# A change to a kernel

A Trainium2 kernel in raw Bass. Each change is traced through the code before it is run; then its result is given, and at the end why.

## The inputs

From the reference program:

~~~python
D_MODEL = 1024
BATCH = 1
SEQ = 256
DEPTH = 1
DEC_BATCH = 8
DEC_SEQ = 8
PAST_LEN = 2048
PAGE_SIZE = 128
MIX_WIDTH = D_MODEL
POOL_WIDTH = MIX_WIDTH // 2
GMLP_WIDTH = MIX_WIDTH - POOL_WIDTH
POOL_WINDOWS = (2, 4, 8, 16)
N_POOL_GROUPS = len(POOL_WINDOWS)
POOL_GROUP = POOL_WIDTH // N_POOL_GROUPS
POOL_HIST = max(POOL_WINDOWS) - 1
CHUNK = 128
N_GMLP_HEADS = 4
GMLP_HEAD = GMLP_WIDTH // N_GMLP_HEADS
IN_WIDTH = POOL_WIDTH + 2 * GMLP_WIDTH
N_EXPERT_GROUPS = 4
EXPERTS_PER_GROUP = 8
N_EXPERTS = N_EXPERT_GROUPS * EXPERTS_PER_GROUP
TOP_K_INNER = 2
D_EXPERT = D_MODEL // 2
PLE_DIM = 256
EPS = 1e-6
kernel_name = 'hybrid_pool_gmlp_hmoe_decode_step'
_drawn_inputs = setup_inputs
def setup_inputs(seed: int = 0) -> dict:
    key = jax.random.key(seed)
    ks = jax.random.split(key, 32)
    f = jnp.float32
    nrm = lambda k, shape, s: jax.random.normal(k, shape, f) * s
    gain = lambda k, shape: 1.0 + 0.05 * jax.random.normal(k, shape, f)
    return {
        'x_prompt': nrm(ks[0], (BATCH, SEQ, D_MODEL), 1.0),
        'x_sample': nrm(ks[1], (DEC_BATCH, DEC_SEQ, D_MODEL), 1.0),
        'state_pool': nrm(ks[2], (DEPTH, DEC_BATCH, POOL_HIST, POOL_WIDTH), 0.5),
        'p_prompt': nrm(ks[3], (DEPTH, BATCH, SEQ, PLE_DIM), 1.0),
        'p_sample': nrm(ks[4], (DEPTH, DEC_BATCH, DEC_SEQ, PLE_DIM), 1.0),
        'g_mix': gain(ks[5], (DEPTH, D_MODEL)),
        'w_in': nrm(ks[6], (DEPTH, D_MODEL, IN_WIDTH), D_MODEL ** -0.5),
        'w_pool': nrm(ks[7], (DEPTH, N_POOL_GROUPS, POOL_GROUP, POOL_GROUP), POOL_GROUP ** -0.5),
        'pool_scale': gain(ks[8], (DEPTH, POOL_WIDTH)),
        'g_v': gain(ks[9], (DEPTH, GMLP_WIDTH)),
        'b_v': nrm(ks[10], (DEPTH, GMLP_WIDTH), 0.02),
        'w_spatial': nrm(ks[11], (DEPTH, N_GMLP_HEADS, CHUNK, CHUNK), CHUNK ** -0.5),
        'b_spatial': gain(ks[12], (DEPTH, N_GMLP_HEADS, CHUNK)),
        'w_out': nrm(ks[13], (DEPTH, MIX_WIDTH, D_MODEL), MIX_WIDTH ** -0.5),
        'g_ffn': gain(ks[14], (DEPTH, D_MODEL)),
        'w_rg': nrm(ks[15], (DEPTH, D_MODEL, N_EXPERT_GROUPS), D_MODEL ** -0.5),
        'b_rg': nrm(ks[16], (DEPTH, N_EXPERT_GROUPS), 0.01),
        'w_re': nrm(ks[17], (DEPTH, D_MODEL, N_EXPERTS), D_MODEL ** -0.5),
        'b_re': nrm(ks[18], (DEPTH, N_EXPERTS), 0.01),
        'w_eg': nrm(ks[19], (DEPTH, N_EXPERTS, D_MODEL, D_EXPERT), D_MODEL ** -0.5),
        'w_eu': nrm(ks[20], (DEPTH, N_EXPERTS, D_MODEL, D_EXPERT), D_MODEL ** -0.5),
        'w_ed': nrm(ks[21], (DEPTH, N_EXPERTS, D_EXPERT, D_MODEL), D_EXPERT ** -0.5),
        'w_ple': nrm(ks[22], (DEPTH, PLE_DIM, D_MODEL), PLE_DIM ** -0.5),
        'g_ple': gain(ks[23], (DEPTH, D_MODEL)),
        'w_ple_gate': nrm(ks[24], (DEPTH, D_MODEL, D_MODEL), D_MODEL ** -0.5),
        'g_final': gain(ks[25], (D_MODEL,)),
    }
def setup_inputs(seed=0):
    import zlib
    import numpy as np
    out = dict(_drawn_inputs(seed))
    spreads = {}
    factors = {'b_v': 2.726, 'b_rg': 4.766, 'b_re': 5.126, 'g_ple': 7.73}
    for name, (base, spread) in spreads.items():
        noise = np.random.default_rng([zlib.crc32(name.encode()), seed]).standard_normal(out[name].shape)
        drawn = base * np.exp(spread * noise) if base else spread * noise
        out[name] = __import__('jax').numpy.asarray(drawn.astype(out[name].dtype))
    for name, factor in factors.items():
        out[name] = (out[name] * factor).astype(out[name].dtype)
    return out
~~~

## The kernel

This version passes the check below. Parts that the changes do not touch are left out, as marked.

~~~python
from contextlib import ExitStack
import numpy as np
import concourse.bass as bass
from concourse import mybir
from concourse.alu_op_type import AluOpType as ALU
ACT = mybir.ActivationFunctionType
AX = mybir.AxisListType
F32 = mybir.dt.float32
F32R = mybir.dt.float32r
BF16 = mybir.dt.bfloat16
I32 = mybir.dt.int32
U32 = mybir.dt.uint32
P = 128
D = 1024
KC = D // P
SEQ, DEC_B, DEC_L = 256, 8, 8
NS = DEC_B * DEC_L
NT = SEQ + NS
TILES = 3
ROWS = [P, P, NS]
W = 512
# ... lines 22 to 26 left out
NE = 32
# ... lines 28 to 30 left out
SLOTS = 48
PASSES = -(-NT // SLOTS)
HALF = 64
SPREAD = 3
ODD_END = HALF + SLOTS
PAIRS = NE // 2
RING = 6
BLOCK = 512
MBLOCKS = 8
UBLOCKS = 4
SPLITS = (4, 3)
# ... lines 42 to 44 left out
ROUNDS = PAIRS + 1
HI_RING = 4
NOWHERE = 4096.0
EMPTY = 1024
def need(eng, sem, value):
    if not (isinstance(value, int) and value <= 0):
# ... lines 51 to 58 left out
def build(nc, x_prompt, x_sample, state_pool, p_prompt, p_sample, g_mix, w_in, w_pool, pool_scale,
# ... lines 60 to 62 left out
    ctx = ExitStack()
    with ctx:
        ctx.enter_context(nc.allow_non_contiguous_dma(reason="small transposed weights"))
        def sem(name):
            return ctx.enter_context(nc.semaphore(name))
        hn_rows = nc.dram_tensor("hn_rows", (NT, D), F32, kind="Internal").ap()
        moe_rows, more_rows = (nc.dram_tensor(name, (2 * NT, D), F32, kind="Internal").ap()
# ... lines 70 to 76 left out
        w_out_v = w_out[0].rearrange("(k p) n -> p k n", p=P)
        w_gate_v = w_ple_gate[0].rearrange("(p k) n -> p (k n)", k=KC)
        def sb(name, shape, dt=F32, stack=ctx):
            return stack.enter_context(nc.sbuf_tensor(name, shape, dt))
        with ExitStack() as whole:
            ring = sb("ring", [P, RING, MBLOCKS * BLOCK], stack=whole)
# ... lines 83 to 89 stand in the diff
        stat = sb("stat", [P, 16, TILES])
        cw = sb("cw", [P, 2, TILES])
        g_cols = sb("g_cols", [P, 3, KC])
        place = sb("place", [P, TILES, NE])
        tok = sb("tok", [P, TILES, 3], BF16)
        e_row = sb("e_row", [P, NE])
        e_pair = sb("e_pair", [P, PAIRS])
        row_in = sb("row_in", [P, PAIRS + 1], I32)
        row_out = sb("row_out", [P, 2, PAIRS + 1], I32)
        cur = sb("cur", [P, 3], I32)
        most = sb("most", [P, 1], I32)
        spare = sb("spare", [1, 2])
        with ExitStack() as mixer:
            def sa(name, shape, dt=F32):
                return sb(name, shape, dt, mixer)
            perm = sa("perm", [P, TILES, KC, P])
            nT = sa("nT", [P, KC, TILES * P])
            mixT = sa("mixT", [P, KC, NT])
            vt = sa("vt", [P, TILES, W])
            g_row = sa("g_row", [P, D])
# ... lines 110 to 116 left out
        with ExitStack() as experts:
            hi_all = sb("hi", [P, HI_RING // 2 * sum(SPLITS) * BLOCK], F32R, experts)
            with ExitStack() as whole:
                second = sb("second", [P, MBLOCKS * BLOCK], F32, whole)
            second_low = sb("second_low", [P, MBLOCKS * BLOCK], F32R, experts)
            xr = sb("xr", [P, KC, 2, 2, HALF], F32R, experts)
            xz = sb("xz", [P, 2, P], F32, experts)
            h32 = sb("h32", [P, 4, P], F32, experts)
            hr = sb("hr", [P, 4, 2, HALF], F32R, experts)
            gu = sb("gu", [P, 2, 4, P], F32, experts)
            sg = sb("sg", [P, 4, SLOTS], F32, experts)
            yo = sb("yo", [P, D], F32, experts)
            comb = sb("comb", [P, NT], F32, experts)
        win = win_all[:, 0:2 * NG * EXT].rearrange("p (a g n) -> p a g n", a=2, g=NG)
# ... lines 131 to 137 stand in the diff
        def raw(n, u):
            off = (u % 2) * UBLOCKS * BLOCK
            return (second[:, :] if in_second(n, u) else ring[:, u // 2, :])[:, off:off + UBLOCKS * BLOCK]
        def lo(n, u):
            off = (u % 2) * UBLOCKS * BLOCK
            return (second_low[:, :] if in_second(n, u) else ring_low[:, u // 2, :])[:, off:off + split(u)]
        low_ones = win_all[:, 1024:1024 + P].bitcast(BF16).rearrange("p (a q) -> p a q", a=2)
        p_tok = mixT[:, 0:3, 0:PLE]
        pT = ple[:, 2, D - 2 * TILES * P:D].rearrange("p (k t) -> p k t", k=2)
        small_w = ring[:, 5, 0:2 * D]
        gv_row, bv_row = ring[:, 5, 2 * D:2 * D + W], ring[:, 5, 2 * D + W:3 * D]
# ... lines 149 to 158 left out
        bsp = ring[:, 5, 3 * D:3 * D + NG * P].rearrange("p (h t) -> p h t", h=NG)
        late_row = perm[:, TILES - 1].rearrange("p a b -> p (a b)")
        root_row = late_row[:, 0:NT]
        diag = late_row[:, NT:NT + TILES * P].rearrange("p (t q) -> p t q", t=TILES)
        ones = late_row[:, NT + TILES * P:NT + (TILES + 1) * P]
        g_mix_col, g_ffn_col, g_ple_col = (g_cols[:, n, :] for n in range(3))
        h_half = xg[0:NS, 0:BLOCK]
# ... lines 166 to 171 left out
        junk = win[:, :, :, :].rearrange("p a g n -> p (a g n)")[:, 0:TILES * D].rearrange(
# ... lines 173 to 178 left out
        sig = (mixT_flat[:, 0:D], win_flat[:, 0:D], mixT_flat[:, D:2 * D])
# ... lines 180 to 190 left out
        def take(n, parts=P):
# ... lines 192 to 194 left out
            return win_flat[0:parts, a:a + n]
# ... lines 196 to 200 left out
        top_u, g_u = take_t(8).bitcast(U32), take_t(8).bitcast(U32)
# ... lines 202 to 205 left out
        r_a, r_b = (em.rearrange("p t e -> p (t e)")[:, n * PAIRS:(n + 1) * PAIRS] for n in range(2))
        taken[0] += taken[0] % 2
        before, ones_b = low_ones[:, 0, :], low_ones[:, 1, :]
        tok_f = cols[:, 68:68 + 2 * TILES].rearrange("p (t c) -> p t c", t=TILES)
        ps = ctx.enter_context(nc.psum_tensor("ps", [P, 8, 512], F32))
        p_gu, p_t, p_y, p_x = ps[:, 0:2, :], ps[:, 2, :], ps[:, 3:5, :], ps[:, 5:7, :]
        p_last = p_x
        IDX, FIRST_IDX, LOGITS, LOGIT_ROWS, PLACES = 7, 4, 6, 7, 5
        p_t = p_t[:, 0:2 * 4 * SLOTS].rearrange("p (g j s) -> p g j s", g=2, j=4)
# ... lines 215 to 239 left out
        pT_s, pT_f, ple_s, ple_f = sem("p_transposed"), sem("pT_copied"), sem("ple_done"), sem("ple_copied")
# ... lines 241 to 254 left out
        iota_s, sel_r, idx_s, rows_r, most_r = (sem(n) for n in (
            "slot_numbers", "selection_ready", "slots_picked", "slot_rows_ready", "most_ready"))
        pads, turns = sem("pads_zeroed"), sem("pool_turns")
        pass_done, scattered = sem("pass_done"), sem("all_scattered")
        hi_ready, lo_ready, unit_done = sem("hi_ready"), sem("lo_ready"), sem("unit_done")
        gu_copied, t_done, silu_done, h_step, hr_ready = (sem(n) for n in (
            "gate_up_copied", "gate_up_transposed", "silu_done", "hidden_step", "hidden_ready"))
        y_copied, y_added = sem("y_copied"), sem("y_added")
# ... lines 263 to 268 stand in the diff
            "rows_zeroed", "weights_placed", "weights_turned", "weights_copied"))
        half_y, half_a, mixed_s = sem("half_y_copied"), sem("half_y_added"), sem("last_pair_mixed")
        passes_s, more_in, more_s, more_w = (sem(n) for n in (
            "passes_done", "more_rows_in", "more_rows_added", "last_weights_again"))
        turn_again, gain_again, more_c = sem("turned_again"), sem("gained_again"), sem("more_chain")
        moe_in = [[sem(f"moe_in{t}_{c}") for c in range(2)] for t in range(TILES)]
        gate_in, gl_in, gc_in = sem("gate_in"), sem("last_gain_in"), sem("gate_gain_in")
# ... lines 276 to 280 left out
        def load_busiest(eng):
            eng.wait_ge(most_r, 1)
            return eng.value_load(most[0:1, 0:1], min_val=0, max_val=NT)
        def over_pass(eng, one_pass, before_more, after_more):
            busiest = one_pass(0)
            with eng.If(busiest > SLOTS):
                before_more()
                with eng.Fori(1, PASSES) as q:
                    with eng.If(busiest > q * SLOTS):
                        one_pass(q)
                after_more()
        def over_rounds(eng, q, step):
            step(q * ROUNDS, 0, q, True, False)
            if isinstance(q, int):
                step(q * ROUNDS + 1, 1, q, False, False)
            with eng.Fori(2 if isinstance(q, int) else 1, PAIRS) as i:
                step(q * ROUNDS + i, i, q, False, False)
            busiest = load_busiest(eng) if isinstance(q, int) else None
            step(q * ROUNDS + PAIRS, PAIRS, q, False, True)
# ... lines 300 to 302 left out
        def scattered_by(q, m):
            return (m if isinstance(q, int) else m - 1) * 16
        def has(u, first, last):
            down_b = u // 2 == 2
            return down_b if last else not (first and down_b)
        def counted(u, first, last):
            return {(True, False, 3): 3, (False, True, 4): 5, (False, True, 5): 7}.get((first, last, u), 1)
        def wait_for_buffer(eng, n, u, last, size):
            if last:
                before = u + (UNITS - 1 - u) // size * size
                eng.wait_ge(unit_done, (n - 1) * UNITS + before + 1)
            elif not (isinstance(n, int) and n * UNITS + u < size):
                eng.wait_ge(unit_done, n * UNITS + u - size + 1)
        @block.sync
        def _(sp):
# ... lines 318 to 332 left out
            sp.dma_start(w_ple_sb[:, :, :], w_ple[0].rearrange("(p k) n -> p k n", k=2)).then_inc(ple_in, 16)
# ... lines 334 to 346 left out
            def load_slots(n, i, slots, last=False):
                for slot in slots:
                    sp.wait_ge(unit_done, (n - 1) * UNITS + 2 * slot + 2)
                    kind, of_b = ((0, 0), (1, 0), (2, -1), (0, 1), (1, 1), (2, 0))[slot]
                    src = expert_w[kind][bass.ds(i * 2 + of_b, 1), :, :].rearrange("o p n -> (o p) n")
                    if last:
                        cut = UBLOCKS * BLOCK
                        sp.dma_start(ring[:, slot, 0:cut], src[:, 0:cut]).then_inc(raw_in[slot], 16)
                        sp.dma_start(ring[:, slot, cut:], src[:, cut:]).then_inc(last_in, 16)
                    else:
                        sp.dma_start(ring[:, slot, :], src).then_inc(raw_in[slot], 16)
# ... lines 358 to 366 left out
            def store_hn(t):
                sp.wait_ge(normed, t + 1)
                sp.dma_start(hn_rows[t * P:t * P + ROWS[t], :], hn_row[t]).then_inc(hn_out, 16)
            def first_pair():
                for slot, tenant, count, kind, e in ((1, v_s, TILES, 1, 0), (0, a_s, NG, 0, 0),
# ... lines 372 to 375 left out
                    if slot == 0:
                        store_mixer()
                        sp.wait_ge(const_s, 3)
                        for rows in (moe_rows, more_rows):
                            sp.dma_start(rows.rearrange("(j p) d -> p j d", p=P),
                                         xg[:, :].unsqueeze(1).to_broadcast([P, 2 * NT // P, D])).then_inc(zeroed, 16)
# ... lines 382 to 386 left out
            def one_pass(q):
                n = q * ROUNDS
                if isinstance(q, int):
# ... lines 390 to 399 left out
                with sp.Fori(2 if isinstance(q, int) else 1, PAIRS - 1) as i:
                    load_slots(n + i, i, (3, 4, 5))
                    load_slots(n + i + 1, i + 1, (0, 1, 2))
                load_slots(n + PAIRS - 1, PAIRS - 1, (3, 4, 5))
                busiest = load_busiest(sp) if isinstance(q, int) else None
                load_slots(n + PAIRS, PAIRS, (2,), last=True)
                if isinstance(q, int):
                    sp.wait_ge(unit_done, UNITS * (PAIRS - 1) + 4)
                    for e in range(2):
                        sp.wait_ge(y_scat[e], 16 * (PAIRS - 1))
# ... lines 410 to 416 left out
            def load_gate(s, done):
                sp.wait_ge(unit_done, UNITS * (PAIRS - 1) + 2 * (3 + s) + 2)
                sp.dma_start(ring[:, 3 + s, :], w_gate_v[:, 4 * D * s:4 * D * (s + 1)]).then_inc(done, 16)
            def load_gain(done):
                sp.wait_ge(unit_done, UNITS * PAIRS)
                sp.dma_start(ring[:, 5, 0:D], g_final.rearrange("(o d) -> o d", o=1).partition_broadcast(P).rearrange(
                    "q o d -> q (o d)")).then_inc(done, 16)
            def load_rows(rows, t, done):
                r = ROWS[t]
                for c in range(2):
                    sp.dma_start(ring[0:r, c, t * D:(t + 1) * D],
                                 rows[c * NT + t * P:c * NT + t * P + r, :]).then_inc(done[c], 16)
# ... lines 429 to 445 left out
            for half in range(2):
                cut = slice(half * BLOCK, (half + 1) * BLOCK)
                sp.wait_ge(y_s, TILES + half)
                sp.dma_start(y_rows[LAST_ORDER[-1]][:, cut], ple[:, LAST_ORDER[-1], cut]).then_inc(out_s, 16)
# ... lines 450 to 454 left out
        def _(pool):
# ... lines 456 to 465 left out
            for base in (0, -HALF):
                link(nc.gpsimd.affine_select(out=fold[:, :], in_=fold[:, :], compare_op=ALU.not_equal,
                                             fill=1.0, base=base, pattern=[[-1, SLOTS]],
                                             channel_multiplier=1))
            link(nc.gpsimd.memset(xg[:, :], 0.0))
            link(nc.gpsimd.iota(e_row[:, :], [[1, NE]], base=0, channel_multiplier=0,
                                allow_small_or_imprecise_dtypes=True))
            for e in range(2):
                link(nc.gpsimd.iota(e_pair[e * HALF:(e + 1) * HALF, :], [[2, PAIRS]], base=e, channel_multiplier=0,
# ... lines 475 to 495 left out
            def slot_numbers():
                nc.gpsimd.iota(slot_no[:, 0:SLOTS], [[1, SLOTS // SPREAD], [SLOTS // SPREAD, SPREAD]], base=0,
                               channel_multiplier=0, allow_small_or_imprecise_dtypes=True)
                nc.gpsimd.memset(slot_no[:, SLOTS:HALF], -NOWHERE).then_inc(iota_s, 1)
            def gather(x, i, q):
                need(pool, x_done, x)
                pool.sem_inc(turns, 1)
                nc.gpsimd.tensor_copy(cur[:, 0:1], row_in[:, bass.ds(i, 1)]).then_inc(cur_in, 1)
                pool.wait_ge(cur_in, q * PAIRS + i)
                pool.sem_inc(turns, 1)
# ... lines 506 to 513 stand in the diff
                copies = 2 * (m if isinstance(q, int) else m - 1)
                for e in range(2):
                    mine = slice(e * HALF, e * HALF + SLOTS)
                    need(pool, y_scat[e], scattered_by(q, m))
                    pool.sem_inc(turns, 1)
                    nc.gpsimd.tensor_copy(cur[0:SLOTS, 1 + e:2 + e],
                                          row_out[0:SLOTS, e, bass.ds(i, 1)]).then_inc(cur_out, 1)
# ... lines 521 to 523 left out
                    nc.gpsimd.indirect_dma_start(
                        rows, bass.IndirectOffsetOnAxis(cur[0:SLOTS, 1 + e:2 + e].bitcast(U32), 0), yo[mine, :], None,
                        bounds_check=2 * NT - 1, oob_is_err=False).then_inc(y_scat[e], 16)
            def step(n, i, q, first, last):
                if first:
                    pool.wait_ge(rows_r, 2 * q + 2)
# ... lines 530 to 532 left out
                if not first and not (last and isinstance(q, int)):
                    scatter(q, q * PAIRS + i - 1, i - 1)
# ... lines 535 to 539 left out
            def one_pass(q):
                if isinstance(q, int):
# ... lines 542 to 552 left out
                pool.wait_ge(rows_r, 2 * q + 1)
                pool.sem_inc(turns, 1)
                gather_rows()
                if isinstance(q, int):
                    zero(xr[:, :, :, :, SLOTS:HALF].bitcast(F32), xz[:, :, SLOTS:P],
                         h32[:, :, SLOTS:P], hr[:, :, :, SLOTS:HALF].bitcast(F32))
                busiest = over_rounds(pool, q, step)
                for e in range(2):
                    pool.wait_ge(y_scat[e], (q + 1) * (16 * PAIRS) - 16)
# ... lines 562 to 569 left out
        def _(pe):
            mm = nc.tensor.matmul
# ... lines 572 to 580 left out
            def keep_warm(n, bank):
                for _ in range(n):
                    mm(ps[:, bank, :], ident[:, :], ident[:, :].unsqueeze(1).to_broadcast([P, BLOCK // P, P]),
# ... lines 584 to 592 left out
            def v_product(t, r):
                pe.wait_ge(nT_f, t + 1)
                for k in range(KC):
                    if t == 0 and k % (KC // 2) == 0:
                        pe.wait_ge(wv_in[k // (KC // 2)], 16)
                    for half in range(2 if t == TILES - 1 else 1):
                        cols_v = slice(half * W // 2, half * W // 2 + W // 2) if t == TILES - 1 else slice(0, W)
                        last = mm(ps[at_half(t, half), t, cols_v], nT[:, k, t * P:t * P + r],
                                  w_v[:, k, cols_v], start=k == 0, stop=k == KC - 1)
                last.then_inc(v_s, 1)
            def a_product(g):
                for k in range(KC):
                    last = mm(ps[:, 4 + g, 0:NT], w_a[:, k, g * P:(g + 1) * P], nT[:, k, 0:NT],
                              start=k == 0, stop=k == KC - 1)
                last.then_inc(a_s, 1)
            def u_product(g):
                need(pe, a_f, g)
                for k in range(KC):
                    last = mm(ps[:, u_bank[g], 0:NT], w_u[:, k, g * P:(g + 1) * P], nT[:, k, 0:NT],
# ... lines 612 to 616 left out
            mm(ps[:, ROOT_ROW, 0:TILES * P], ones, diag.rearrange("p t q -> p (t q)"),
# ... lines 618 to 664 left out
            for g in range(NG):
                for c in range(2):
                    mm(ps[:, g // 2, (g % 2) * SEQ + c * P:(g % 2) * SEQ + (c + 1) * P],
                       vt[:, c, g * P:(g + 1) * P], wsT[:, g, :], start=True, stop=True)
                last = mm(ps[:, SP_SAMPLE, g * NS:(g + 1) * NS], vt[0:NS, 2, g * P:(g + 1) * P], bd[:, g, :],
# ... lines 670 to 674 left out
            for g in range(NG):
# ... lines 676 to 678 left out
                mm(ps[:, mix_bank[g], 0:NT], wpl[:, g, :], mixT[:, g, :], start=True, stop=True).then_inc(pl_s, 1)
# ... lines 680 to 683 left out
            def w_out_product(t, r, order, midway):
                for n, (half, k) in enumerate(order):
# ... lines 686 to 689 left out
                    w = ring[:, 3 + k // 4, (k % 4) * D + half * BLOCK:(k % 4) * D + (half + 1) * BLOCK]
                    last = mm(ps[at_half(t, half), h_bank[t] + half, :], mixT[:, k, t * P:t * P + r], w,
# ... lines 692 to 698 left out
            def logits(t):
# ... lines 700 to 703 left out
                for k in range(KC):
                    last = mm(ps[0:ROWS[t], LOGIT_ROWS, t * (NG + NE):(t + 1) * (NG + NE)],
# ... lines 706 to 713 left out
            def ple_product(n):
# ... lines 715 to 720 left out
                for k in range(2):
                    done = mm(ps[0:ROWS[t], ple_bank[n], :], pT[:, k, t * P:t * P + ROWS[t]],
                              w_ple_sb[:, k, half * BLOCK:(half + 1) * BLOCK], start=k == 0, stop=k == 1)
                done.then_inc(ple_s, 1)
# ... lines 725 to 728 left out
            for t in range(TILES):
                for c in range(t + 1):
                    mm(ps[:, PLACES, t * NE:(t + 1) * NE], before if c == t else ones_b, memb[:, c, :],
                       start=c == 0, stop=c == t)
            for c in range(TILES):
                last = mm(ps[:, PLACES, TILES * NE:(TILES + 1) * NE], ones_b, memb[:, c, :],
                          start=c == 0, stop=c == TILES - 1)
            last.then_inc(pos_s, 1)
            def pick_slots(q, n):
                bank, pairs_n = ((FIRST_IDX, 1), (IDX, PAIRS))[n]
                pe.wait_ge(sel_r, 2 * q + n + 1)
                for i in range(pairs_n):
                    for t in range(TILES):
                        both = sel[:, t, 2 * i:2 * i + 2, :].rearrange("p e s -> p (e s)")
                        last = mm(ps[:, bank, 3 * i:3 * i + 3], both, tok[:, t, :],
                                  start=t == 0, stop=t == TILES - 1)
                last.then_inc(idx_s, 1)
            def turn_x(x):
                pe.wait_ge(x_gath, (x + 1) * 16)
                for k in range(KC):
                    last = tr(p_x[:, k // 4, (k % 4) * P:(k % 4) * P + ODD_END],
                              xg[0:ODD_END, k * P:(k + 1) * P])
                last.then_inc(x_done, 1)
            def multiply(n, u, first, last):
                pe.wait_ge(lo_ready, n * UNITS + u + 1)
                slot, e, down = u // 2, u // 6, u % 6 >= 4
                for b in range(UBLOCKS):
                    blk = (u % 2) * UBLOCKS + b
                    if down:
                        out, z = (p_last if last else p_y)[:, blk % 2, :], h32[:, blk // 2, :]
                        parts = hr[:, blk // 2, :, :].rearrange("p a s -> p (a s)")
                        begin, end = blk < 2, blk >= MBLOCKS - 2
                    else:
                        out, z = p_gu[:, slot % 3, :], xz[:, e, :]
                        parts = xr[:, blk, e, :, :].rearrange("p a s -> p (a s)")
# ... lines 764 to 770 stand in the diff
                done.then_inc(unit_done, counted(u, first, last))
            def turn_hidden(x):
                if isinstance(x, int) and x == 0:
                    pe.wait_ge(ple_f, 6)
                pe.wait_ge(gu_copied, 2 * x + 2)
                need(pe, hr_ready, x)
                for c in range(2):
                    for j in range(4):
                        done = mm(p_t[:, c, j, :], gu[:, c, j, :], fold[:, :], start=True, stop=True)
                done.then_inc(t_done, 1)
            def step(n, i, q, first, last):
# ... lines 782 to 787 stand in the diff
                    if u == 4:
                        pe.wait_ge(hr_ready, x)
                        if not last:
                            pe.wait_ge(y_added, x - 1)
                    if u == 10:
# ... lines 793 to 801 stand in the diff
                    turn_hidden(x + 1)
            def one_pass(q):
                pick_slots(q, 0)
                if isinstance(q, int):
                    ple_product(3)
                    ple_product(4)
# ... lines 808 to 810 left out
                if isinstance(q, int):
# ... lines 812 to 814 left out
                if isinstance(q, int):
# ... lines 816 to 827 left out
            def turn_weights():
                pe.wait_ge(rows_r, 2)
                pe.wait_ge(comb_r, 1)
                for t, r in enumerate(ROWS):
                    last = tr(ps[:, IDX, t * P:t * P + r], comb_t[t][0:r, :])
                last.then_inc(comb_s, 1)
            def mix_last(n, half):
                t = LAST_ORDER[n]
                if half == 0:
                    pe.wait_ge(y_added, 2 * PAIRS - 1)
                    pe.wait_ge(half_a, 1)
                else:
                    pe.wait_ge(y_added, 2 * PAIRS)
                mm(ps[0:ROWS[t], 2 * t + half, :], comb[0:ODD_END, t * P:t * P + ROWS[t]],
                   xg[0:ODD_END, half * BLOCK:(half + 1) * BLOCK], start=True, stop=True).then_inc(mixed_s, 1)
# ... lines 843 to 857 left out
            def gate_products(n, which):
                t = LAST_ORDER[n]
                r = ROWS[t]
                for half, k in halves_by_chunk(t)[which]:
                    w = ring[:, 3 + k // 4, (k % 4) * D + half * BLOCK:(k % 4) * D + (half + 1) * BLOCK]
                    done = mm(ps[at_half(t, half), 2 * t + half, :], nT[:, k, t * P:t * P + r], w,
# ... lines 864 to 877 left out
        def _(act):
            acti = nc.scalar.activation
            def square(t, r, col, s_sq, junk):
                acti(junk, h[0:r, t, :], ACT.Square,
# ... lines 882 to 884 left out
            acti(stat[0:1, 13, 0:1], stat[0:1, 14, 0:1], ACT.Sqrt)
# ... lines 886 to 889 left out
            acti(stat[:, 2, :], stat[:, 1, :], ACT.Sqrt).then_inc(rt_s, 1)
# ... lines 891 to 895 left out
            for t, r in enumerate(ROWS):
# ... lines 897 to 899 left out
                for half in range(2 if t == TILES - 1 else 1):
                    cut = slice(half * W // 2, half * W // 2 + W // 2) if t == TILES - 1 else slice(0, W)
                    rows_t = at_half(t, half)
                    last = acti(vt[0:r, t, cut], ps[rows_t, t, cut], ACT.Gelu_apprx_tanh,
                                scale=stat[rows_t, 3, t:t + 1])
                last.then_inc(v_f, 1)
                if t == 0:
                    act.wait_ge(rB_s, 1)
                    acti(root_row, ps[:, ROOT_ROW, 0:NT], ACT.Copy).then_inc(rB_f, 1)
            act.wait_ge(set_s, 1)
            acti(wsT[:, :, :], ps[:, 3, :].rearrange("p (h t) -> p h t", h=NG), ACT.Copy).then_inc(wsp_f, 1)
            act.wait_ge(v_ms, 3)
            acti(stat[:, 6, :], stat[:, 5, :], ACT.Sqrt).then_inc(v_rt, 1)
            act.wait_ge(set_s, 2)
            acti(bd, ps[0:NS, 1, 0:NG * NS].rearrange("p (h t) -> p h t", h=NG), ACT.Copy).then_inc(wsp_f, 1)
            def gelu_u(g):
                act.wait_ge(u_m, g + 1)
                acti(mixT[:, NG + g, :], mixT[:, NG + g, :], ACT.Gelu_apprx_tanh).then_inc(u_f, 1)
# ... lines 918 to 920 left out
            for g in range(NG):
                act.wait_ge(pl_s, g + 1)
                acti(mixT[:, g, :], ps[:, mix_bank[g], 0:NT], ACT.Copy, scale=psc[:, g:g + 1]).then_inc(pl_f, 1)
            gelu_u(NG - 1)
            acti(stat[0:1, 13, 0:1], stat[0:1, 14, 0:1], ACT.Sqrt)
            for t, r in enumerate(ROWS):
                if t == TILES - 1:
                    act.wait_ge(wo_s, TILES)
                    act.wait_ge(zeroed, 32)
                    acti(h_half, ps[at_half(t, 1), h_bank[t] + 1, :], ACT.Copy).then_inc(half_f, 1)
                act.wait_ge(h_s, t + 1)
                square(t, r, 8, sq, ext_flat[0:r, 0:D])
                act.wait_ge(ms, 1 + t + 1)
                acti(stat[0:r, 10, t:t + 1], stat[0:r, 9, t:t + 1], ACT.Sqrt).then_inc(rt_s, 1)
            act.wait_ge(hg_row_s, 1)
            act.wait_ge(rinv_s, 1)
            acti(hn_row[t], hn_row[t], ACT.Copy, scale=stat[0:r, 11, t:t + 1]).then_inc(normed, 1)
            act.wait_ge(ex_in, 1)
            acti(grp_w[:, :, :], grp_x[:, :, :], ACT.Exp).then_inc(ge_s, 1)
            act.wait_ge(ex2_in, 1)
            acti(e_2[:, :, :], m_t[:, :, :], ACT.Exp).then_inc(e2_s, 1)
            def copy_ple(n):
                t, half = n // 2, n % 2
                act.wait_ge(ple_s, n + 1)
                acti(ple[0:ROWS[t], t, half * BLOCK:(half + 1) * BLOCK], ps[0:ROWS[t], ple_bank[n], :],
                     ACT.Copy).then_inc(ple_f, 1)
            def high_x(n):
                act.wait_ge(x_done, n + 1)
                for e in range(2):
                    last = acti(xr[:, :, e, 0, 0:SLOTS],
# ... lines 951 to 956 stand in the diff
                for half in range(2):
                    acti(xg[mine:mine + HALF, half * BLOCK:(half + 1) * BLOCK], y[other:other + HALF, half, :],
                         ACT.Copy).then_inc((half_y, y_copied)[half], 1)
            def copy_y(q, m, e, units, y):
                act.wait_ge(unit_done, units)
                need(act, y_scat[e], scattered_by(q, m))
                mine, other = e * HALF, (1 - e) * HALF
                acti(yo[mine:mine + HALF, :].rearrange("p (b n) -> p b n", b=2),
                     y[other:other + HALF, :, :], ACT.Copy).then_inc(y_copied, 1)
            def high_w(n, i, q, u, first, last):
                if u % 2 == 0:
                    if u == 0 and in_second(n, u):
                        act.wait_ge(second_in, 16)
                    else:
                        other_place = u == 4 or (u == 0 and not (isinstance(n, int) and n == 0))
# ... lines 972 to 979 stand in the diff
                if c == 0:
                    need(act, t_done, x)
                acti(gu[:, c, :, :].rearrange("p j q -> p q j"),
                     p_gu[:, c, :].rearrange("p (q j) -> p q j", j=4), ACT.Copy).then_inc(gu_copied, 1)
            def silu(x):
                act.wait_ge(t_done, x + 1)
                need(act, hr_ready, x)
                acti(sg[:, :, :], p_t[:, 0], ACT.Silu).then_inc(silu_done, 1)
            def step(n, i, q, first, last):
                x = (q * PAIRS + i) * 2
                def high(*units):
                    for u in units:
                        high_w(n, i, q, u, first, last)
                if not (first or last):
                    high(0)
                if not first:
                    copy_gu(n - 1, x - 1, 9)
                if last:
                    high(4, 5)
                if isinstance(n, int) and n == 0:
                    act.wait_ge(hn_out, 16 * TILES)
                    act.wait_ge(lg_s, TILES)
                    high(0)
                    copy_ple(0)
                    copy_ple(1)
                    high(1)
                    copy_ple(2)
                    copy_ple(3)
                    high(2)
                    copy_ple(4)
                    act.wait_ge(pads, 1)
# ... lines 1011 to 1019 stand in the diff
                if last:
                    silu(x - 1)
                if last and isinstance(n, int):
                    copy_last_y(0, (n - 1) * UNITS + 12, p_y)
                elif not first:
                    copy_y(q, q * PAIRS + i - 1, 0, (n - 1) * UNITS + 12, p_y)
                if not last and not (isinstance(n, int) and n == 0):
                    high(3)
                if not (first or last):
                    silu(x - 1)
                if not (first or last):
# ... lines 1031 to 1042 stand in the diff
                elif not first:
                    copy_y(q, q * PAIRS + i - 1, 1, n * UNITS + 6, p_last if last else p_y)
                if not last:
                    high(10)
                    silu(x)
                    high(11)
# ... lines 1049 to 1057 left out
            for n, t in enumerate(LAST_ORDER):
                r = ROWS[t]
                act.wait_ge(h2_s, n + 1)
                acti(junk2[0:r, t, :], h[0:r, t, :], ACT.Square,
                     accum_out=stat[0:r, 0, t:t + 1]).then_inc(sq2, 1)
                act.wait_ge(ms2, n + 1)
                acti(stat[0:r, 2, t:t + 1], stat[0:r, 1, t:t + 1], ACT.Sqrt).then_inc(rt2, 1)
            def square_half(n, t, half):
                r, cut = ROWS[t], slice(half * BLOCK, (half + 1) * BLOCK)
                act.wait_ge(h3_s, 2 * n + half + 1)
                acti(ext_flat[0:r, cut], h[0:r, t, cut], ACT.Square,
                     accum_out=stat[0:r, 8 + 4 * half, t:t + 1]).then_inc(sq2, 1)
            for n, t in enumerate(LAST_ORDER):
                r = ROWS[t]
                act.wait_ge(scale2, n + 1)
                for half in range(2):
                    act.wait_ge(gt_s, 2 * n + half + 1)
                    rows_t = at_half(t, half)
                    acti(sig[t][0:r, half * BLOCK:(half + 1) * BLOCK], ps[rows_t, 2 * t + half, :], ACT.Sigmoid,
# ... lines 1077 to 1079 left out
                if n < TILES - 1:
                    acti(stat[0:1, 13, t:t + 1], stat[0:1, 14, t:t + 1], ACT.Sqrt)
                    act.wait_ge(h3_s, 2 * n + 2)
                    acti(ext_flat[0:r, 0:D], h[0:r, t, :], ACT.Square,
                         accum_out=stat[0:r, 8, t:t + 1]).then_inc(sq2, 1)
                else:
                    acti(stat[0:1, 13, t:t + 1], stat[0:1, 14, t:t + 1], ACT.Sqrt)
                    square_half(n, t, 1)
                act.wait_ge(ms2, TILES + n + 1)
                acti(stat[0:r, 10, t:t + 1], stat[0:r, 9, t:t + 1], ACT.Sqrt).then_inc(rt2, 1)
        @block.vector
        def _(dve):
            V = nc.vector
            link = chain(dve, vec_c)
            def mean_square(t, r, col, done):
                return V.tensor_scalar(stat[0:r, col + 1, t], stat[0:r, col, t], 1.0 / D, EPS, ALU.mult, ALU.add
# ... lines 1096 to 1102 left out
            for t, r in enumerate(ROWS):
# ... lines 1104 to 1107 left out
                out, src = turned(t, r, 4 + 2 * (t % 2))
                V.tensor_tensor(out, src, g_mix_col.unsqueeze(2).to_broadcast([P, KC, r]), ALU.mult).then_inc(nT_f, 1)
# ... lines 1110 to 1121 left out
            def copy_a(g):
                dve.wait_ge(a_s, g + 1)
                sample = root_row[:, SEQ:NT]
                V.tensor_tensor(zp[:, g, :], ps[:, 4 + g, 0:SEQ], root_row[:, 0:SEQ], ALU.mult)
                V.tensor_tensor(a_new[:, g, :], ps[:, 4 + g, SEQ:NT], sample, ALU.mult)
                V.tensor_tensor(zs[:, g, :, HIST:EXT_B], ps[:, 4 + g, SEQ:NT].rearrange("p (b l) -> p b l", b=DEC_B),
                                sample.rearrange("p (b l) -> p b l", b=DEC_B), ALU.mult).then_inc(a_f, 1)
            def v_norm(t):
                r = ROWS[t]
                link(V.tensor_scalar(vt[0:r, t, :], vt[0:r, t, :], mv[0:r, t, 0:1], stat[0:r, 7, t:t + 1],
                                     ALU.subtract, ALU.mult))
# ... lines 1133 to 1163 left out
            src = ext
            for w in range(NG):
                d, dst = 1 << w, win[:, w % 2]
                a = 2 * d - 1
                link(V.tensor_tensor(dst[:, w:NG, a:EXT], src[:, w:NG, a:EXT], src[:, w:NG, a - d:EXT - d],
                                     ALU.add))
                src = dst
            def pool_group(g):
                s = win[:, g % 2, g, :]
                V.scalar_tensor_tensor(out=mixT[:, g, 0:SEQ], in0=s[:, HIST:EXT_S], scalar=1.0 / (2 << g),
                                       in1=zp[:, g, :], op0=ALU.mult, op1=ALU.subtract)
# ... lines 1175 to 1179 left out
                V.tensor_tensor(mixT[:, g, 0:16], mixT[:, g, 0:16], zp[:, g, 0:16],
                                ALU.subtract).then_inc(pooled, 1)
            def scale_u(g):
                dve.wait_ge(u_s, g + 1)
                V.tensor_tensor(mixT[:, NG + g, :], ps[:, u_bank[g], 0:NT], root_row, ALU.mult).then_inc(u_m, 1)
# ... lines 1185 to 1223 left out
            def add_mixed(t):
# ... lines 1225 to 1230 left out
                else:
                    V.tensor_tensor(h[0:r, t, 0:BLOCK], h[0:r, t, 0:BLOCK], ps[0:r, h_bank[t], :], ALU.add)
                    dve.wait_ge(half_f, 1)
                    V.tensor_tensor(h[0:r, t, BLOCK:D], h[0:r, t, BLOCK:D], h_half, ALU.add).then_inc(h_s, 1)
# ... lines 1235 to 1240 left out
            def copy_turned(t):
                dve.wait_ge(nT_s, TILES + t + 1)
                out, src = turned(t, ROWS[t], hn_bank[t])
                V.tensor_copy(out, src).then_inc(nT_f, 1)
# ... lines 1245 to 1285 left out
            V.tensor_tensor(grp_x, grp[:, :, 0:NG], bc(top[:, :, 0:1], NG), ALU.subtract).then_inc(ex_in, 1)
# ... lines 1287 to 1299 left out
            V.tensor_tensor(m_t, top[:, :, 1:2], top[:, :, 0:1], ALU.subtract).then_inc(ex2_in, 1)
# ... lines 1301 to 1319 left out
            def first_slots(q, step):
# ... lines 1321 to 1325 left out
                V.tensor_tensor(cur[:, 0:1], r_a[:, 0:1], ps[:, FIRST_IDX, 1:2], ALU.add).then_inc(rows_r, 1)
            def all_slots(q, step):
                dve.wait_ge(idx_s, 2 * q + 2)
                out = ps[:, IDX, 0:3 * PAIRS].rearrange("p (i c) -> p i c", c=3)
# ... lines 1330 to 1332 left out
                V.tensor_copy(row_in[:, 0:PAIRS], r_a)
                for e in range(2):
                    mine = slice(e * HALF, e * HALF + SLOTS)
                    last = V.scalar_tensor_tensor(out=row_out[0:SLOTS, e, 0:PAIRS], in0=r_b[mine], scalar=float(NT),
                                                  in1=r_a[mine], op0=ALU.mult, op1=ALU.add)
                last.then_inc(rows_r, 1)
# ... lines 1339 to 1349 left out
            def place_weights():
                n = 2 * PAIRS - 2
# ... lines 1352 to 1357 left out
                for t in range(TILES):
                    last = V.tensor_tensor(comb_t[t].rearrange("p (e s) -> p e s", e=2), sel[:, t, n:n + 2, :],
                                           both_w[:, t, :].unsqueeze(2).to_broadcast([P, 2, HALF]), ALU.mult)
                last.then_inc(comb_r, 1)
            def low_x(x):
                dve.wait_ge(xhi_done, x + 1)
# ... lines 1364 to 1372 stand in the diff
                mine = slice(e * HALF, (e + 1) * HALF)
                y = yo[mine, :].rearrange("p (b n) -> p b n", b=2)
                V.tensor_tensor(y, out[mine, :, :], y, ALU.add).then_inc(y_added, 1)
            def add_last_y(e, out):
                mine = slice(e * HALF, (e + 1) * HALF)
                for half in range(2):
                    cut = slice(half * BLOCK, (half + 1) * BLOCK)
                    if half == 0:
                        dve.wait_ge(half_y, e + 1)
                    else:
                        dve.wait_ge(y_copied, 2 * PAIRS - 1 + e)
                    ins = V.tensor_tensor(xg[mine, cut], out[mine, half, :], xg[mine, cut], ALU.add)
                    if half == 0 and e == 1:
                        ins.then_inc(half_a, 1)
                    elif half == 1:
# ... lines 1388 to 1394 stand in the diff
                need(dve, unit_done, units)
                V.tensor_tensor(h32[:, :, 0:SLOTS], sg[:, :, :], p_t[:, 1], ALU.mult).then_inc(h_step, 1)
                dve.wait_ge(h_step, x * 2 + 1)
                V.tensor_copy(hr[:, :, 0, 0:SLOTS], h32[:, :, 0:SLOTS]).then_inc(h_step, 1)
                dve.wait_ge(h_step, x * 2 + 2)
                V.tensor_tensor(hr[:, :, 1, 0:SLOTS], h32[:, :, 0:SLOTS],
                                hr[:, :, 0, 0:SLOTS].bitcast(F32), ALU.subtract).then_inc(hr_ready, 1)
            def step(n, i, q, first, last):
                x = (q * PAIRS + i) * 2
                def low(*units):
                    for u in units:
                        low_w(n, u, first, last)
                if isinstance(n, int) and n == 0:
# ... lines 1408 to 1410 left out
                    choose(1, PAIRS)
# ... lines 1412 to 1417 left out
                elif not last:
                    low(0)
                    low_x(q * PAIRS + i)
# ... lines 1421 to 1425 left out
                if last and isinstance(n, int):
# ... lines 1427 to 1429 left out
                elif not first:
# ... lines 1431 to 1433 left out
                if not (first or last):
# ... lines 1435 to 1438 left out
                if last and isinstance(n, int):
                    add_last_y(1, p_last)
                elif not first:
# ... lines 1442 to 1446 left out
            def one_pass(q):
                if not isinstance(q, int):
# ... lines 1449 to 1454 left out
                    step_q(V.tensor_scalar(place[:, :, :], place[:, :, :], float(-SLOTS), None, ALU.add))
                    first_slots(q, step_q)
                    choose(1, PAIRS)
                    all_slots(q, step_q)
                busiest = over_rounds(dve, q, step)
                if isinstance(q, int):
# ... lines 1461 to 1471 left out
            def add_rows(n, c):
                t = LAST_ORDER[n]
                r = ROWS[t]
                return V.scalar_tensor_tensor(out=h[0:r, t, :], in0=ring[0:r, c, t * D:(t + 1) * D],
# ... lines 1476 to 1480 left out
            def add_mixed_last(n):
                t = LAST_ORDER[n]
                r = ROWS[t]
                for half in range(2):
                    cut = slice(half * BLOCK, (half + 1) * BLOCK)
                    dve.wait_ge(mixed_s, 2 * n + half + 1)
                    last = V.tensor_tensor(h[0:r, t, cut], h[0:r, t, cut], ps[0:r, 2 * t + half, :], ALU.add)
# ... lines 1488 to 1508 left out
            def gate_scale(n):
# ... lines 1510 to 1512 left out
                V.tensor_scalar(stat[0:r, 1, t:t + 1], stat[0:r, 0, t:t + 1], 1.0 / D, EPS,
# ... lines 1514 to 1530 left out
            for n, t in enumerate(LAST_ORDER):
                r = ROWS[t]
                for half in range(2):
                    cut = slice(half * BLOCK, (half + 1) * BLOCK)
                    dve.wait_ge(sig_s, 2 * n + half + 1)
                    link(V.tensor_tensor(ple[0:r, t, cut], ple[0:r, t, cut], sig[t][0:r, cut], ALU.mult))
                    V.tensor_tensor(h[0:r, t, cut], h[0:r, t, cut], ple[0:r, t, cut], ALU.add).then_inc(h3_s, 1)
                    if n == TILES - 1:
                        dve.wait_ge(h3_s, 2 * n + half + 1)
                        V.tensor_tensor(ple[:, t, cut], h[:, t, cut], g_last[:, cut], ALU.mult).then_inc(hg_s, 1)
# ... lines 1541 to 1548 left out
                else:
# ... lines 1550 to 1556 left out
                    for half in range(2):
                        cut = slice(half * BLOCK, (half + 1) * BLOCK)
# ... lines 1559 to 1579 left out
~~~

## The check

Each version is built for the chip and then run in the instruction-level simulator with its race detector on. The run must end, and the outputs must be finite and agree with the reference within bounds. A version can fail by a data race, a semaphore race, a deadlock, NaN or inf, wrong values, a read of memory that it has not written, or a refusal by the build. The simulator fills memory that was never written with NaN and refuses most reads of bytes that still belong to an earlier tile.

## Change 1, to the kernel above

~~~diff
--- before.py
+++ after.py
@@ -83,7 +83,9 @@
         ring_low = sb("ring_low", [P, RING, MBLOCKS * BLOCK], F32R)
         h = sb("h", [P, TILES, D])
         ple = sb("ple", [P, TILES, D])
-        w_ple_sb = sb("w_ple_sb", [P, 2, D])
+        with ExitStack() as whole:
+            w_ple_sb = sb("w_ple_sb", [P, 2, D], stack=whole)
+        hi_first = sb("hi_first", [P, SPLITS[0] * BLOCK], F32R)
         xg = sb("xg", [P, D])
         ident = sb("ident", [P, P])
         fold = sb("fold", [P, SLOTS])
@@ -131,7 +133,9 @@
         hi_at = [sum(SPLITS[n % 2] for n in range(u)) * BLOCK for u in range(HI_RING)]
         def split(u):
             return SPLITS[u % 2] * BLOCK
-        def hi(u):
+        def hi(n, u):
+            if u == 6 and isinstance(n, int) and n == 0:
+                return hi_first[:, :]
             return hi_all[:, hi_at[u % HI_RING]:hi_at[u % HI_RING] + split(u)]
         def in_second(n, u):
             return u < 2 and isinstance(n, int) and n == 1
@@ -263,6 +267,7 @@
         y_scat = [sem(f"y{e}_scattered") for e in range(2)]
         cur_in, cur_out, x_gath = sem("gather_rows_set"), sem("scatter_rows_set"), sem("x_gathered")
         x_done, xhi_done, xr_ready = sem("x_transposed"), sem("x_high"), sem("x_ready")
+        xz_ready = sem("x_whole_ready")
         scale2, half_f = sem("gate_scale"), sem("half_copied")
         gate_begun = sem("first_gate_chunks_done")
         zeroed, comb_r, comb_s, comb_f = (sem(n) for n in (
@@ -506,8 +511,8 @@
                 gather_rows()
             def gather_rows():
                 nc.gpsimd.indirect_dma_start(
-                    xg[0:ODD_END, :], None, hn_rows,
-                    bass.IndirectOffsetOnAxis(cur[0:ODD_END, 0:1].bitcast(U32), 0),
+                    xg[:, :], None, hn_rows,
+                    bass.IndirectOffsetOnAxis(cur[:, 0:1].bitcast(U32), 0),
                     bounds_check=NT - 1, oob_is_err=False).then_inc(x_gath, 16)
             def scatter(q, m, i):
                 rows = moe_rows if isinstance(q, int) else more_rows
@@ -764,7 +769,7 @@
                         begin, end = blk == 0, blk == MBLOCKS - 1
                     cut = slice(b * BLOCK, (b + 1) * BLOCK)
                     if b < SPLITS[u % 2]:
-                        mm(out, parts, hi(u)[:, cut], start=begin, stop=False)
+                        mm(out, parts, hi(n, u)[:, cut], start=begin, stop=False)
                         done = mm(out, parts, lo(n, u)[:, cut], start=False, stop=end)
                     else:
                         done = mm(out, z, raw(n, u)[:, cut], start=begin, stop=end)
@@ -782,6 +787,7 @@
                 x = (q * PAIRS + i) * 2
                 if not last:
                     pe.wait_ge(xr_ready, q * PAIRS + i + 1)
+                    pe.wait_ge(xz_ready, q * PAIRS + i + 1)
                 for u in range(UNITS):
                     if not has(u, first, last):
                         continue
@@ -793,9 +799,9 @@
                         turn_x(n + 1)
                         pe.wait_ge(hr_ready, x + 1)
                         need(pe, y_added, x)
-                    if isinstance(n, int) and n == 0 and u == 2:
+                    if isinstance(n, int) and n == 0 and u == 7:
                         turn_weights()
-                    if not last and u == 6:
+                    if not last and u == (7 if first else 6):
                         turn_hidden(x)
                     multiply(n, u, first, last)
                 if not last:
@@ -951,6 +957,8 @@
                                 p_x.rearrange("p b (k s) -> p (b k) s", s=P)[:, :, e * HALF:e * HALF + SLOTS],
                                 ACT.Copy)
                 last.then_inc(xhi_done, 1)
+                acti(xz[:, :, 0:SLOTS], p_x[:, (KC - 1) // 4, (KC - 1) % 4 * P:].rearrange(
+                    "p (e s) -> p e s", e=2)[:, :, 0:SLOTS], ACT.Copy).then_inc(xz_ready, 1)
             def copy_last_y(e, units, y):
                 act.wait_ge(unit_done, units)
                 mine, other = e * HALF, (1 - e) * HALF
@@ -972,8 +980,11 @@
                         act.wait_ge(raw_in[u // 2], (q * PAIRS + i) * 16 + (0 if other_place else 16))
                 elif last:
                     act.wait_ge(last_in, q * 16 + 16)
-                wait_for_buffer(act, n, u, last, HI_RING)
-                acti(hi(u), raw(n, u)[:, 0:split(u)], ACT.Copy).then_inc(hi_ready, counted(u, first, last))
+                if u == 6 and isinstance(n, int) and n == 0:
+                    act.wait_ge(ple_s, 2 * TILES)
+                else:
+                    wait_for_buffer(act, n, u, last, HI_RING)
+                acti(hi(n, u), raw(n, u)[:, 0:split(u)], ACT.Copy).then_inc(hi_ready, counted(u, first, last))
             def copy_gu(n, x, u):
                 c = (u % 6) // 2
                 act.wait_ge(unit_done, n * UNITS + u + 1)
@@ -1011,9 +1022,7 @@
                     high_x(n)
                     high(3)
                     copy_ple(5)
-                    act.wait_ge(rows_r, 2)
-                    act.wait_ge(comb_s, 1)
-                    acti(comb[:, :], ps[:, IDX, 0:NT], ACT.Copy).then_inc(comb_f, 1)
+                    high(6)
                 elif not last:
                     high_x(n)
                     high(1, 2)
@@ -1031,12 +1040,17 @@
                     high(4, 5)
                 if not last:
                     copy_gu(n, x, 1)
-                    high(6)
+                    if not (isinstance(n, int) and n == 0):
+                        high(6)
                     if not first:
                         high(7)
                     copy_gu(n, x, 3)
                     if first:
                         high(7)
+                    if isinstance(n, int) and n == 0:
+                        act.wait_ge(rows_r, 2)
+                        act.wait_ge(comb_s, 1)
+                        acti(comb[:, :], ps[:, IDX, 0:NT], ACT.Copy).then_inc(comb_f, 1)
                     high(8, 9)
                 if last and isinstance(n, int):
                     copy_last_y(1, n * UNITS + 6, p_last)
@@ -1364,9 +1378,8 @@
                 src = p_x.rearrange("p b (k s) -> p (b k) s", s=P)
                 for e in range(2):
                     cut = slice(e * HALF, e * HALF + SLOTS)
-                    V.tensor_tensor(xr[:, :, e, 1, 0:SLOTS], src[:, :, cut],
-                                    xr[:, :, e, 0, 0:SLOTS].bitcast(F32), ALU.subtract)
-                    last = V.tensor_copy(xz[:, e, 0:SLOTS], src[:, KC - 1, cut])
+                    last = V.tensor_tensor(xr[:, :, e, 1, 0:SLOTS], src[:, :, cut],
+                                           xr[:, :, e, 0, 0:SLOTS].bitcast(F32), ALU.subtract)
                 last.then_inc(xr_ready, 1)
             def add_y(x, e, out):
                 dve.wait_ge(y_copied, x + 1)
@@ -1388,7 +1401,7 @@
                         ins.then_inc(y_added, 1)
             def low_w(n, u, first, last):
                 dve.wait_ge(hi_ready, n * UNITS + u + 1)
-                V.tensor_tensor(lo(n, u), raw(n, u)[:, 0:split(u)], hi(u).bitcast(F32),
+                V.tensor_tensor(lo(n, u), raw(n, u)[:, 0:split(u)], hi(n, u).bitcast(F32),
                                 ALU.subtract).then_inc(lo_ready, counted(u, first, last))
             def hidden(x, units):
                 dve.wait_ge(silu_done, x + 1)
~~~

### Trace

1. Hunks in order.
 - `w_ple_sb` goes into a closed `ExitStack`, and `hi_first` [P, 2048] F32R follows it.
 - `hi(n, u)` returns `hi_first` for n = 0, u = 6.
 - New semaphore `xz_ready`.
 - The gather fills all 128 rows of `xg` from `cur[:, 0:1]`.
 - `multiply` uses `hi(n, u)`.
 - PE `step` waits on `xz_ready`. `turn_weights` moves from u = 2 to u = 7, and `turn_hidden(x)` moves to u = 7 when `first`.
 - ACT `high_x` writes `xz` from bank 6.
 - `high_w` for (0, 6) waits `ple_s` 6 instead of calling `wait_for_buffer`.
 - ACT step 0: the comb copy moves behind `high(7)`, and `high(6)` moves ahead of `copy_gu(n, x, 1)`.
 - DVE `low_x` loses its `xz` copy; `low_w` uses `hi(n, u)`.

2. `hi_first` space. `w_ple_sb` is 2·1024·4 = 8192 bytes per partition and `hi_first` is 4·512·4 = 8192. The stack closes before the second allocation, as it does for `ring` and `ring_low`, so the bytes coincide and the total does not grow. Does ACT overwrite weights still being read? `ple_product` has PE read `w_ple_sb` and increments `ple_s` once per product, six in all. `act.wait_ge(ple_s, 2 * TILES)` needs all six, and `copy_ple(5)` just ahead needs 6 as well. Closed.

3. Unit counts. In the first step `has` drops u = 4 and 5, and `counted(3)` is 3. `hi_ready` then runs 1, 2, 3, 6, and u = 6 makes it 7. Moving `high(6)` right behind `high(3)` keeps the numeric order, and `low_w(0, 6)` waits for 7. For u = 10 the buffer wait is `unit_done` ≥ 7, which also covers the old tenant u = 2 of the same `hi_all` part. For u = 7 it is ≥ 4, met when u = 3 brings the count to 6. These hold.

4. Gather of 128 rows. Does `cur[112:128, 0]` hold data? `first_slots` writes `cur[:, 0:1]` and `gather` copies `row_in[:, i]`, all partitions both times. `both` has 2·64 = 128 columns, so the index product covers 128 rows. `bounds_check=NT - 1` skips empties, and pool's `memset(xg[:, :], 0.0)` has covered every row. `copy_last_y(1)` already touched rows 64 to 127 under the same waits. No fault here.

5. The new `xz` copy. Its source is `p_x[:, 1, 384:]`, 128 columns viewed as (2, 64) and cut to 48, so columns 0..47 and 64..111. `turn_x` writes columns 0..111. The shape [P, 2, 48] matches `xz[:, :, 0:48]`, and ACT may read PSUM. Is `xz` still being read by the previous pair? Units 7 and 9 are its last readers, and PE issues `turn_x(n + 1)` at u = 10, so `x_done` follows them. PE waits for `xz_ready` at q·PAIRS + i + 1, one increment per non-last round. Write-after-read and read-after-write are both ordered.

6. Bank 6 in that copy. `last.then_inc(xhi_done, 1)` is on an instruction issued before the `xz` copy. DVE `low_x` waits only for `xhi_done` and then reads `src`, banks 5 and 6. ACT and DVE can therefore read bank 6, in the same quadrants, together. The Trainium skill's PSUM page says that two engines on one bank and quadrant collide, reads against reads included. Previously every DVE read of `p_x` came after ACT's last one. This is a hazard on the chip; whether the simulator reports a pair of reads is not visible here.

7. PE order in the first step. Formerly `turn_hidden(0)` stood before `multiply(0, 6)` and carried `pe.wait_ge(gu_copied, 2 * x + 2)`, so both PSUM copies of expert 0 were finished. Now the PE order is 0, 1, 2, 3, 6, [turn_weights, turn_hidden], 7. `multiply(0, 6)` has slot 3, and `out` is `p_gu[:, 3 % 3, :]`, bank 0, with `begin` true at blk 0. Units 0 and 1 left expert 0's gate result in bank 0, and ACT reads it with `copy_gu(0, 0, 1)`, c = 0. What keeps the write behind that read?

8. Candidates. `multiply(0, 6)` waits for `lo_ready` ≥ 7 only. The PE branches in front of it are u == 4, u == 10 and u == 7, and none applies at u = 6. `lo_ready` 7 comes from `low_w(0, 6)`, which waits for `hi_ready` 7 from ACT's `high(6)`. In step 0 ACT now issues `high_x(0)`, `high(3)`, `copy_ple(5)`, `high(6)`, and only afterwards `copy_gu(n, x, 1)`. The chain therefore ends before the read. Earlier, `high(6)` stood after `copy_gu(n, x, 1)`, which alone would have ordered it.

9. Could DVE supply the order ahead of `low(6)`? Its step 0 lines are partly left out. `hidden(0)` cannot stand there, because it needs `silu_done`, hence `t_done`, hence the moved `turn_hidden`. The printed DVE functions for this step wait on `hi_ready` and `xhi_done`, both incremented ahead of `copy_gu`. A wait on `gu_copied` there would have had no use before the change.

10. A later pass with `first` true and q a register: `high(6)` stays behind `copy_gu(n, x, 1)`, so ACT's queue, `hi_ready` and `lo_ready` put the read before the PE write. A middle round keeps `turn_hidden` at u = 6, with its `gu_copied` wait. In the last round no unit 6 exists. Only n = 0 is open.

11. Bank 1 at n = 0: `multiply(0, 8)` writes slot 4 % 3 = 1, after `turn_hidden(0)` at u = 7 with `gu_copied` ≥ 2. That bank is ordered, and the gap is bank 0 only.

12. Deadlock? `turn_hidden(0)` needs `copy_gu` 1 and 3, which need `unit_done` 2 and 4; units 0 to 3 supply 6. `turn_weights` needs `rows_r` 2 and `comb_r`, which come from DVE. ACT's comb copy waits for `comb_s`, which PE gives before unit 7 without needing anything behind that copy. No cycle among the printed lines.

13. Weighing. The PE overwrite of `p_gu` bank 0 at unit 6 of round 0 has no semaphore path from ACT's read of the same bytes, and it happens in every run. Typical timing may let the copy win, since DVE's subtraction takes time, but a race detector looks for the ordering. The shared reads of bank 6 come second. Expected result: a data race on PSUM bank 0, with values likely right otherwise.

Verdict before the run: it fails with a data race (chance of passing: 10 in 100).

### Result

The version failed with a data race.

~~~text
PsumBankConflict: PSUM bank conflict (core 0): DVE READ(ps) and the earlier Activation READ(ps) both use PSUM bank 6, partitions 0-31, and nothing orders them: the earlier instruction is Activation instruction #48 and engine DVE is only synchronized with Activation instructions through #47.
Prior Instruction I-2344 : ACT Activation out=[dt.float32@xz_set:[[256, 128], [128, 2], [1, 48]]] in=[dt.float32@ps_set+3456:[[4096, 128], [64, 2], [1, 48]], 0, 1, 0] func=ActivationFunctionType.Copy  update:S[x_whole_ready]++1
Current Instruction I-3153 : DVE TensorTensor wait:S[x_high]>=1 out=[dt.float32r@xr_set+64:[[2048, 128], [256, 8], [1, 48]]] in=[dt.float32@ps_set+2560:[[4096, 128], [128, 8], [1, 48]], dt.float32@xr_set:[[2048, 128], [256, 8], [1, 48]]] op=AluOpType.subtract 
~~~

## Trying a fix

Step 6 found this fault: ACT #48 is the `xz` copy that raises x_whole_ready, and the DVE subtraction waits only for x_high ≥ 1, hence #47, on bank 6. `low_x` has to wait for `xz_ready` too. Steps 7 and 8 leave bank 0 open; PE needs `gu_copied` before unit 6.

~~~diff
--- before.py
+++ after.py
@@ -800,4 +800,6 @@
                         pe.wait_ge(hr_ready, x + 1)
                         need(pe, y_added, x)
+                    if isinstance(n, int) and n == 0 and u == 6:
+                        pe.wait_ge(gu_copied, 1)
                     if isinstance(n, int) and n == 0 and u == 7:
                         turn_weights()
@@ -1376,4 +1378,5 @@
             def low_x(x):
                 dve.wait_ge(xhi_done, x + 1)
+                dve.wait_ge(xz_ready, x + 1)
                 src = p_x.rearrange("p b (k s) -> p (b k) s", s=P)
                 for e in range(2):
~~~

`xz_ready` rises once per call of `high_x`, as `xhi_done` does, so x + 1 is the right count and puts DVE behind ACT's last read of bank 6. `gu_copied` ≥ 1 comes from `copy_gu(0, 0, 1)`, which needs only units 0 and 1, so unit 6 cannot close a cycle there. The main risk is a hidden fault in left-out lines, such as an earlier tenant of `xz` or the moved `turn_weights`. Chance of passing: 77 in 100.

The patched version failed with a data race.

~~~text
RaceCondition: Single-core race (core 0)
WRITE(gu) without proper synchronization with prior op READ(win) which is DVE instruction #169, but this WRITE is only synchronized with DVE instructions through #165.
Prior Instruction I-3166 : DVE TensorCopy wait:S[vector_chain]>=62 out=[dt.int32@row_in_set:[[17, 128], [1, 16]]] in=[dt.float32@win_set+480:[[4480, 128], [1, 16]]] 
Current Instruction I-2353 : ACT Activation wait:S[unit_done]>=2 out=[dt.float32@gu_set:[[1024, 128], [1, 128], [128, 4]]] in=[dt.float32@ps_set:[[4096, 128], [1, 512]], 0, 1, 0] func=ActivationFunctionType.Copy  update:S[gate_up_copied]++1
~~~

### A second try, on top of the first

The first fault is gone: the bank 6 message no longer appears, and one that it hid now shows. ACT's `copy_gu(0, 0, 1)` writes `gu`, whose bytes overlap `win`. DVE #169, the copy of `r_a` into `row_in` in `all_slots`, reads those bytes, while ACT is ordered only behind DVE #165. Before the change ACT waited for `rows_r` 2 and `comb_s` 1 ahead of that copy. The change moved both waits behind it. A wait for `rows_r` 2 would cover #169, but `place_weights` and the PE reads of `comb_t` come later, and they likely use neighbouring bytes. Both waits therefore return to the place before `copy_gu`, behind `high(6)`. `comb_s` must then come before PE waits for `gu_copied`, so `turn_weights` moves from u = 7 to u = 6.

~~~diff
--- before.py
+++ after.py
@@ -801,7 +801,6 @@
                         need(pe, y_added, x)
                     if isinstance(n, int) and n == 0 and u == 6:
+                        turn_weights()
                         pe.wait_ge(gu_copied, 1)
-                    if isinstance(n, int) and n == 0 and u == 7:
-                        turn_weights()
                     if not last and u == (7 if first else 6):
                         turn_hidden(x)
@@ -1042,4 +1041,7 @@
                     high(4, 5)
                 if not last:
+                    if isinstance(n, int) and n == 0:
+                        act.wait_ge(rows_r, 2)
+                        act.wait_ge(comb_s, 1)
                     copy_gu(n, x, 1)
                     if not (isinstance(n, int) and n == 0):
@@ -1051,6 +1053,4 @@
                         high(7)
                     if isinstance(n, int) and n == 0:
-                        act.wait_ge(rows_r, 2)
-                        act.wait_ge(comb_s, 1)
                         acti(comb[:, :], ps[:, IDX, 0:NT], ACT.Copy).then_inc(comb_f, 1)
                     high(8, 9)
~~~

ACT again writes `gu` only after `all_slots`, `place_weights` and `turn_weights`, as before the change, while `high(6)` keeps its early place and `hi_first`. PE gives `comb_s` before it waits for `gu_copied`, and DVE gave `comb_r` before unit 2 in the passing version, so no cycle is expected. A later fault in the register passes, or over the 128-row gather, could still show. Chance of passing: 82 in 100.

The patched version passed the check.

The run confirms that the two new waits (`xz_ready` and `gu_copied`), the two returned waits (`rows_r` and `comb_s`) and the moved `turn_weights` pass together; the patched version was not run on a chip. They cure both reported faults with real order. `rows_r` 2 alone covers the read that the second message names. `comb_s`, and with it the move to u = 6, rests on a guess at where `comb_t` and the inputs of `place_weights` lie. The patch puts `turn_weights` ahead of unit 6 in place of unit 7, still later than before the change, and lets `gu` be written only after it. The bank 0 wait was not tested alone.

## Why change 1 failed

The first fault is decided by the rule of the Trainium skill's PSUM page: two engines may not be in one bank and quadrant together, read against read included. A wait on `xhi_done` covers only what ACT issued up to that increment. Before the change DVE wrote `xz` itself, so in `high_x` no ACT read of `p_x` followed the increment.

The second fault has another rule: where two tensors share bytes, a write to one has to be ordered after the earlier uses of those bytes through the other. `rows_r` and `comb_s` looked like waits for the `comb` copy, but standing ahead of `copy_gu` in ACT's queue they also guarded `gu`.

A chip is exposed to the first. By that page overlapping readers raise `PSUM_COLLISION` and mostly get wrong data. Whether these two short reads meet in a cycle was not run.

The trace in hindsight. The outcome, a data race, was reached by another cause: step 13 rests on bank 0, while the first message names the bank 6 pair, which step 6 had found.

Step 13's "The shared reads of bank 6 come second" is false: PE waits for `xr_ready` before unit 0, so `low_x(0)` precedes unit 6.

Step 6's "every DVE read of `p_x` came after ACT's last one" is false: `add_last_y` reads half 0 after `half_y`, while ACT may still copy half 1. Those are different banks. Its doubt about a pair of reads is settled.

The trace missed the fault over `gu`. Step 1 lists the move of the `comb` copy, and step 12 tests its waits for deadlock only; no step asks what else they ordered.

The bank 0 gap of steps 7 and 8 stands in the printed lines and is likely real. The patched version closes it with `pe.wait_ge(gu_copied, 1)`; no run shows it failing.

Steps 9 and 12 lean on left-out DVE lines.

To carry over. When a PSUM read moves to another engine, check that any two accesses by different engines to one bank and quadrant are ordered, in either direction, even if both only read. A semaphore incremented before an engine's last read of the bank does not cover that read. When a wait moves down an engine's queue, check every instruction that it used to precede, above all the first write to a tensor that shares bytes with an earlier one. When two unordered pairs are found, place each in the round before ranking them.
